# A change to a kernel

A Trainium2 kernel in raw Bass. Each change is traced through the code before it is run; then its result is given, and at the end why.

## The inputs

From the reference program:

~~~python
D_MODEL = 1024
BATCH = 1
SEQ = 256
DEPTH = 2
MLA_HEADS = 6
MLA_Q_RANK = 384
MLA_KV_RANK = 256
MLA_NOPE = 64
MLA_ROPE = 32
MLA_QK = MLA_NOPE + MLA_ROPE
MLA_V = 64
DIFF_HEADS = 4
DIFF_QK = 64
DIFF_V = 2 * DIFF_QK
GQA_HEADS = 6
GQA_KV_HEADS = 2
GQA_GROUP = GQA_HEADS // GQA_KV_HEADS
GQA_DIM = 64
GRID_W = 64
Q_BLOCK = 128
ROPE_THETA = 10000.0
EPS = 1e-6
FFN_HIDDEN = -(-(8 * D_MODEL) // (3 * 256)) * 256
IN_SIZES = [
    MLA_Q_RANK, MLA_KV_RANK, MLA_ROPE,
    DIFF_HEADS * 2 * DIFF_QK, DIFF_HEADS * 2 * DIFF_QK, DIFF_HEADS * DIFF_V,
    GQA_HEADS * GQA_DIM, GQA_KV_HEADS * GQA_DIM, GQA_KV_HEADS * GQA_DIM,
]
IN_WIDTH = sum(IN_SIZES)
IN_OFFSETS = [int(v) for v in np.cumsum(IN_SIZES)[:-1]]
MIX_WIDTH = MLA_HEADS * MLA_V + DIFF_HEADS * DIFF_V + GQA_HEADS * GQA_DIM
HEAD_DIM = 64
NA_HEADS = 8
NA_WIDTH = NA_HEADS * HEAD_DIM
NA_KH_MAX = 8
NA_KW = 16
NA_QCOLS = 16
NA_KCOLS = NA_QCOLS + NA_KW
SW_HEADS = 8
SW_KV_HEADS = 2
SW_WINDOW = 128
def setup_inputs(seed=0):
    out = dict(first_inputs(seed))
    for name, value in second_inputs(seed + 1).items():
        if name != "x":
            out[name + "_2"] = value
    return out
def setup_inputs(seed=0):
    import zlib
    import numpy as np
    out = dict(_drawn_inputs(seed))
    spreads = {}
    factors = {'mla_q_norm': 8.0,
     'mla_kv_norm': 8.0,
     'mla_q_gain': 8.0,
     'mla_k_gain': 8.0,
     'diff_q_gain': 4.109,
     'diff_k_gain': 3.832,
     'diff_out_gain': 4.325,
     'gqa_q_gain': 8.0,
     'gqa_k_gain': 8.0,
     'ffn_norm': 3.022,
     'emb_ln_g_2': 7.748,
     'emb_ln_b_2': 7.743,
     'b_gate_2': 34.288,
     'na_rpb_2': 8.0,
     'sw_sink_2': 64.0}
    for name, (base, spread) in spreads.items():
        noise = np.random.default_rng([zlib.crc32(name.encode()), seed]).standard_normal(out[name].shape)
        drawn = base * np.exp(spread * noise) if base else spread * noise
        out[name] = __import__('jax').numpy.asarray(drawn.astype(out[name].dtype))
    for name, factor in factors.items():
        out[name] = (out[name] * factor).astype(out[name].dtype)
    return out
~~~

## The kernel

This version passes the check below. Parts that the changes do not touch are left out, as marked.

~~~python
import math
from contextlib import ExitStack
import numpy as np
import concourse.bass as bass
from concourse import mybir
F32 = mybir.dt.float32
F32R = mybir.dt.float32r
I32 = mybir.dt.int32
U32 = mybir.dt.uint32
ALU = mybir.AluOpType
ACT = mybir.ActivationFunctionType
AX = mybir.AxisListType
P = 128
S = 256
TB = S // P
D = 1024
KD = D // P
LAYERS = 2
# ... lines 19 to 23 left out
MH, MQR, MKVR, MNOPE, MROPE, MV = 6, 384, 256, 64, 32, 64
MQK = MNOPE + MROPE
DH, DQ = 4, 64
DV = 2 * DQ
GH, GKV, GD = 6, 2, 64
C_CQ, C_CKV = 0, MQR
C_KR = C_CKV + MKVR
C_DQ = C_KR + MROPE
C_DK = C_DQ + 2 * DH * DQ
C_GQ = C_DK + 2 * DH * DQ
C_GK = C_GQ + GH * GD
C_GV = C_GK + GKV * GD
C_DV = C_GV + GKV * GD
W_IN1 = C_DV + DH * DV
MIX = MH * MV + DH * DV + GH * GD
O_ORDER = [3, 4, 5, 6, 0, 1, 2, 7, 8, 9]
FF1 = 2816
HD = 64
# ... lines 42 to 60 left out
def chunks_in1():
    return [(C_CQ, MQR), (C_CKV, MKVR + MROPE), (C_DQ, 2 * DH * DQ), (C_DK, 2 * DH * DQ), (C_DV, DH * DV),
            (C_GQ, GH * GD), (C_GK, 2 * GKV * GD)]
# ... lines 64 to 66 left out
def halves_of(width):
    return 2 if width == 256 else 4
# ... lines 69 to 76 left out
N_NA = W_NA // P
# ... lines 78 to 102 left out
A_H = 0
A_QA = A_H + TB * W_IN1
A_KV = A_QA + TB * MH * MQK
A_KA = A_KV + TB * MH * (MNOPE + MV)
A_MLA = A_KA + TB * MH * MQK
A_T3 = A_MLA + TB * MH * (MQK + MROPE)
A_END = A_T3 + TB * DV
N_QK1 = 2 * DH + GH // GKV + 1
N_QK = N_QK1 + 2 * MH - 2 * DH
# ... lines 112 to 118 left out
N_MAP1 = 2 * DH + GH + MH
N_MAP2 = NH + SH
B_BT = B_SS + 2 * TB * S
NBT = 5
# ... lines 123 to 127 left out
ROPEW = 2 * (MQK + DQ + GD)
F_MQ, F_MK, F_DQ, F_DK, F_GQ, F_GK = 0, MQK, 2 * MQK, 2 * MQK + DQ, 2 * MQK + 2 * DQ, 2 * MQK + 2 * DQ + GD
R_G, R_GS, R_OG, R_LAM = 0, ROPEW, 2 * ROPEW, 2 * ROPEW + DV
ROWV = R_LAM + 4 * DQ
CG_ATTN, CG_FFN, CG_Q, CG_KV = 0, KD, 2 * KD, 2 * KD + MQR // P
CGW = CG_KV + MKVR // P
# ... lines 134 to 148 left out
    def at(self, d=0):
        return self.base + (self.n + d)
# ... lines 151 to 158 left out
def wait(e, sem, value):
    if not isinstance(value, int) or value > 0:
        e.wait_ge(sem, value)
# ... lines 162 to 169 left out
def build(nc, A):
    ctx = ExitStack()
    with ctx:
# ... lines 173 to 183 left out
        O = sb("O", [P, TB, MIX])
# ... lines 185 to 192 left out
        colg = sb("colg", [P, LAYERS, CGW])
# ... lines 194 to 197 left out
        bank = [ctx.enter_context(nc.psum_tensor(f"bank{i}", [P, 512], F32)) for i in range(8)]
        XS = O[:, :, 0:D]
        H = arena[:, A_H:A_QA].rearrange("p (t n) -> p t n", t=TB)
        QA = arena[:, A_QA:A_KV].rearrange("p (t n) -> p t n", t=TB)
        KV = arena[:, A_KV:A_KA].rearrange("p (t n) -> p t n", t=TB)
        KA = arena[:, A_KA:A_MLA].rearrange("p (t n) -> p t n", t=TB)
# ... lines 204 to 206 left out
        BT = arena[:, B_BT:B_T].rearrange("p (b t n) -> p b t n", b=NBT, t=TB)
# ... lines 208 to 223 left out
        sc_mla = arena[:, A_MLA:A_T3]
        t3 = arena[:, A_T3:A_END]
        hT_hi, hT_lo = x_hi[:, KD:KD + 2, :], x_lo[:, KD:KD + 2, :]
        at = [0]
# ... lines 228 to 246 left out
        og_col = sm(1)
# ... lines 248 to 257 left out
        w_used = sem("w_used")
# ... lines 259 to 281 left out
        acc_act = sem("acc_act")
        acc_dve = sem("acc_dve")
        qk_src = sem("qk_src")
        qk_full = sem("qk_full")
        qk_hi = sem("qk_hi")
        qk_lo = sem("qk_lo")
# ... lines 288 to 306 left out
        og_full, og_done = sem("og_full"), sem("og_done")
# ... lines 308 to 327 left out
        def split_hi(e, st, d):
# ... lines 329 to 331 left out
            wait(e, w_used, st.done(d) - SPLIT)
# ... lines 333 to 342 left out
        class Eng:
            def __init__(self, e, kind):
# ... lines 345 to 347 left out
                self.acc = Count()
# ... lines 349 to 351 left out
                self.qks, self.qk = Count(), Count()
# ... lines 353 to 384 left out
        def tp_stage(E, src, blocks, k0, gain=None, parts=1, banks=(4, 5, 6, 7)):
            e = E.e
            E.pairs = (blocks + 1) // 2
            for b0 in range(0, blocks, 2):
# ... lines 389 to 392 left out
                if E.kind == "pe":
                    wait(e, tp_lo, E.tp.at(1 - len(banks)))
# ... lines 395 to 399 left out
                elif E.kind == "act":
# ... lines 401 to 403 left out
                    else:
                        for b in range(nb):
                            i = nc.scalar.activation(x_hi[:, k0 + b0 + b, :], pb[:, b * S:(b + 1) * S], ACT.Copy,
                                                     scale=gain[:, b0 + b:b0 + b + 1])
# ... lines 408 to 424 left out
        def rsqrt(E, at, n):
            if E.kind == "pool":
                E.e.wait_ge(ms_ready, E.rs.at(1))
                r = slice(at, at + n)
                E.e.tensor_tensor(rs[:, r], ms[:, r], half_c[:, r], ALU.pow).then_inc(rs_ready, 1)
            E.rs.n += 1
# ... lines 431 to 451 left out
        def gemm_cols(E, width, evac_act, evac_dve, fresh=False, aside=None, kn=KD):
            e = E.e
            b = 4 + 2 * (E.acc.n % 2)
            per = HALF // width if kn == KD else 1
            nh = kn // per
            if width == 288 or width == 384:
                nh, per = kn // 2, 2
            if E.kind == "pe":
                wait(e, acc_act, E.acc.at(1 - 2))
                wait(e, acc_dve, E.acc.at(1 - 2))
            for hx in range(nh):
                if fresh:
                    need(E, hx * per)
                def use(wh, wl, hx=hx):
                    stride = HALF // per
                    for j in range(per):
                        k = hx * per + j
                        w = slice(j * stride, j * stride + width)
                        for tb in range(TB):
                            t = slice(tb * P, (tb + 1) * P)
                            i = mm3(e, bank[b + tb][:, 0:width], x_hi[:, k, t], x_lo[:, k, t], wh[:, w], wl[:, w],
# ... lines 473 to 477 left out
            if E.kind == "act":
                e.wait_ge(w_used, E.st.done(-1))
                evac_act(bank[b]).then_inc(acc_act, 1)
            if E.kind == "dve":
                e.wait_ge(w_used, E.st.done(-1))
                evac_dve(bank[b + 1]).then_inc(acc_dve, 1)
            E.acc.n += 1
        def gemm_rows(E, nh, k0, b0=0):
# ... lines 486 to 497 left out
        def scalar_rows(E, fn, b0=0):
# ... lines 499 to 507 left out
        def scales(at, n, d):
            return rs[:, at:at + TB * n].rearrange("p (t h) -> p t h", t=TB).unsqueeze(3).to_broadcast([P, TB, n, d])
        def head_squares(E, x, n, d, at, y):
            e = E.e
            E.link(e.tensor_tensor(heads_view(y, n, d), x, x, ALU.mult))
            E.link(e.tensor_reduce(ms[:, at:at + TB * n], y.rearrange("p (m d) -> p m d", d=d), AX.X, ALU.add))
        def mean_ready(E, at, n, d):
            E.e.tensor_scalar(ms[:, at:at + n], ms[:, at:at + n], 1.0 / d, EPS, ALU.mult, ALU.add).then_inc(ms_ready, 1)
# ... lines 516 to 525 left out
        def pair_of(blk, n=2, w=P):
            return qk_t[0:w, blk:blk + n, :], qk_l[0:w, blk:blk + n, :]
        def unit(E, bk, dst, srcs, w=P, scale=1.0, gains=None, lag=1):
            e = E.e
            hi, lo = dst
            nb = len(srcs)
            pb = bank[bk][0:w, 0:nb * S]
            p3 = pb.rearrange("p (b n) -> p b n", n=S)
            if E.kind == "pe":
                wait(e, qk_lo, E.qk.at(1 - lag))
                for b, src in enumerate(srcs):
                    for tb in range(TB):
                        i = e.transpose(pb[:, b * S + tb * P:b * S + (tb + 1) * P], src(tb), ident[:, :])
                i.then_inc(qk_full, 1)
            if E.kind == "act":
                e.wait_ge(qk_full, E.qk.at(1))
                if gains is None:
                    i = nc.scalar.mul(hi, p3, scale)
                else:
                    for b in range(nb):
                        i = nc.scalar.activation(hi[:, b, :], p3[:, b, :], ACT.Copy, scale=gains[:, b:b + 1])
                i.then_inc(qk_hi, 1)
            if E.kind == "dve":
                e.wait_ge(qk_hi, E.qk.at(1))
                if gains is None:
                    i = e.scalar_tensor_tensor(lo, p3, scale, hi.bitcast(F32), ALU.mult, ALU.subtract)
                else:
                    for b in range(nb):
                        i = e.scalar_tensor_tensor(lo[:, b, :], p3[:, b, :], gains[:, b:b + 1],
                                                   hi[:, b, :].bitcast(F32), ALU.mult, ALU.subtract)
                i.then_inc(qk_lo, 1)
            E.qk.n += 1
            if bk == 2:
                E.b2 = E.qk.at()
        def attention(E, maps, aside, act_copies=False, units=None, lag=1):
            e = E.e
            M = len(maps)
# ... lines 563 to 566 left out
                n = sum(by_act(j) == by_act(m) for j in range(m + 1))
                return (pt_act, E.pa.at(n)) if by_act(m) else (pt_dve, E.pd.at(n))
            def copy(m):
                g = E.map.at(m)
                e.wait_ge(pt_full, g + 1)
                wait(e, o_full, g + 1 - 2)
                src = bank[2][:, :].rearrange("p (k n) -> p k n", k=TB)
                if E.kind == "act":
                    nc.scalar.copy(PT[:, m % 2, :, :], src).then_inc(pt_act, 1)
# ... lines 576 to 585 stand in the diff
                    copy(m)
                m = step
                if m < M:
                    a = maps[m]
                    sbk = bank[m % 2]
                    g = E.map.at(m)
                    sc2 = slice(2 * (m % 4), 2 * (m % 4) + 2)
                    if E.kind == "pe":
                        wait(e, p_ready, g + 1 - 2)
                        e.wait_ge(a.get("made", qk_lo), a["ready"]())
# ... lines 596 to 602 left out
                    if E.kind == "dve":
                        e.wait_ge(s_full, g + 1)
                        if "bias" in a:
                            a["bias_wait"](E)
                            wait(e, p_ready, g + 1 - 2)
# ... lines 608 to 617 left out
                        e.tensor_scalar(negm[:, sc2], mx[:, sc2], -a["scale"], None, ALU.mult).then_inc(mx_done, 1)
                    if E.kind == "act":
                        e.wait_ge(mx_done, g + 1)
                        wait(e, pt_full, g + 1 - 2)
                        if "sink" in a:
                            nc.scalar.activation(esink[:, sc2], negm[:, sc2], ACT.Exp, bias=a["sink"], scale=1.0)
                        for tb in range(TB):
                            src = SS[:, m % 2, tb, :] if "bias" in a else sbk[:, tb * S:(tb + 1) * S]
                            j = 2 * (m % 4) + tb
                            i = nc.scalar.activation(PP[:, m % 2, tb, :], src, ACT.Exp, bias=negm[:, j:j + 1],
                                                     scale=a["scale"], accum_out=psum_[:, j:j + 1])
                        i.then_inc(p_ready, 1)
                m = step - lag
                if 0 <= m < M:
                    g = E.map.at(m)
                    tbk = bank[2]
                    if E.kind == "pe":
# ... lines 635 to 637 left out
                        wait(e, qk_lo, E.b2)
# ... lines 639 to 645 left out
                m = step - lag - 1
                if 0 <= m < M:
                    a = maps[m]
                    g = E.map.at(m)
                    w = a["width"]
                    ob = O_BANK
                    sc2 = slice(2 * (m % 4), 2 * (m % 4) + 2)
                    if E.kind == "pe":
                        if m == 0:
                            wait(e, acc_act, values)
                            wait(e, acc_dve, values)
                        e.wait_ge(*copied(m))
                        wait(e, o_done, g)
# ... lines 659 to 663 left out
                    if E.kind == "dve":
# ... lines 665 to 667 left out
                        if a.get("minus"):
                            E.link(e.tensor_scalar(rsum[:, sc2], rsum[:, sc2], nlam[:, 0:1], None, ALU.mult))
                        e.wait_ge(o_full, g + 1)
                        src = ob[:, 0:TB * w].rearrange("p (t n) -> p t n", t=TB)
                        r = rsum[:, sc2].unsqueeze(2).to_broadcast([P, TB, w])
                        if a.get("minus"):
                            tt = t3[:, 0:TB * w].rearrange("p (t n) -> p t n", t=TB)
                            E.link(e.tensor_tensor(tt, src, r, ALU.mult))
                            i = e.tensor_tensor(a["out"], a["out"], tt, ALU.add)
# ... lines 677 to 685 stand in the diff
            E.pd.n += sum(not by_act(m) for m in range(M))
            E.map.n += M
        def add_to_x(E, alpha, banks):
            e = E.e
            if E.kind == "dve":
                for c in range(2):
                    for tb in range(TB):
                        x = X[:, tb, c * 512:(c + 1) * 512]
                        i = e.scalar_tensor_tensor(x, x, alpha, banks[2 * tb + c][:, :], ALU.mult, ALU.add)
# ... lines 695 to 698 left out
        def copy_act(dst):
            return lambda b: nc.scalar.copy(dst, b)
        def first_layer(E, l):
            e = E.e
            if E.kind == "dve":
# ... lines 704 to 706 left out
                for j in range(2):
                    a = R_LAM + 2 * j * DQ
                    i = e.tensor_tensor_reduce(t1[:, 0:DQ], rowv[:, a:a + DQ], rowv[:, a + DQ:a + 2 * DQ], 1.0, 0.0,
# ... lines 710 to 722 left out
            norm_transposes(E, colg[:, l, CG_ATTN:CG_ATTN + KD], (0, 1, 2, 3))
            nd, ng = 2 * DH, GH + GKV
            at_q, at_k, at_g = 0, TB * nd, 2 * TB * nd
# ... lines 726 to 728 left out
            b_gq, b_cq = 2 * nd // 2, 2 * nd // 2 + gg + 1
            def columns(c, n):
                return H[:, :, c:c + n]
            def four(c, h, d):
                return columns(c, h * d).rearrange("p t (h d) -> p t h d", h=h)
            def blk(src, c, n=P):
                return lambda tb: src[:, tb, c:c + n]
            def evacuated():
                if E.kind == "dve":
                    e.wait_ge(acc_act, E.acc.at())
                    drain_dve(E)
            def rotate(part, c, f, at):
                x = four(c, 8, 64)
                if part == 0:
                    if E.kind == "dve":
                        evacuated()
                        head_squares(E, x, 8, 64, at, t1)
                        mean_ready(E, at, TB * 8, 64)
                    rsqrt(E, at, TB * 8)
                elif E.kind == "dve" and part == 1:
                    E.link(turned(E, x, 8, f, [(0, DQ)], heads_view(t1, 8, 64), heads_view(t2, 8, 64), 0))
                    E.link(e.tensor_tensor(t1, t1, t2, ALU.add))
                elif E.kind == "dve" and part == 2:
                    need_rs(E)
                    e.tensor_tensor(x, heads_view(t1, 8, 64), scales(at, 8, 64), ALU.mult).then_inc(qk_src, 1)
                if part == 2:
                    E.qks.n += 1
            def latent_squares():
                if E.kind == "dve":
                    evacuated()
                    for j, (c, n) in enumerate(((C_CQ, MQR), (C_CKV, MKVR))):
                        for tb in range(TB):
                            m = at_l + 2 * j + tb
                            E.link(e.tensor_tensor_reduce(t1[:, 0:n], H[:, tb, c:c + n], H[:, tb, c:c + n],
# ... lines 763 to 784 stand in the diff
                    e.wait_ge(qk_lo, E.qk.at())
                    e.transpose(bank[0][:, 0:P], rowv[:, R_OG:R_OG + DV], ident[:, :]).then_inc(og_full, 1)
                if E.kind == "act":
                    e.wait_ge(og_full, l + 1)
                    nc.scalar.mul(og_col, bank[0][:, 0:1], 1.0 - lambda_init).then_inc(og_done, 1)
            def chunk(j, aside):
                c, n = chunks_in1()[j]
                def scale_act(b):
                    if c == 0:
                        need_scale(E)
                    return nc.scalar.mul(H[:, 0, c:c + n], b[:, 0:n], rsx[:, 0:1])
                def scale_dve(b):
                    if c == 0:
                        need_scale(E)
                    return e.tensor_scalar(H[:, 1, c:c + n], b[:, 0:n], rsx[:, 1:2], None, ALU.mult)
                gemm_cols(E, n, scale_act, scale_dve, fresh=c == 0, aside=aside)
            def latent_rows(kn, n, b0, tiles, dst, j, aside):
                if E.kind == "act":
                    need_rs(E)
                if E.kind == "pe":
                    e.wait_ge(qk_lo, E.qk.at())
                    if b0 == 4:
                        wait(e, acc_act, E.acc.at())
                        wait(e, acc_dve, E.acc.at())
# ... lines 809 to 818 left out
                E.acc.n += 1
                if E.kind in ("act", "dve"):
                    e.wait_ge(w_used, E.st.done(-1))
                for c in range(2):
                    if E.kind == "act":
                        i = nc.scalar.mul(dst[:, 0, c * n:(c + 1) * n], bank[b0 + 2 * c][:, 0:n], rs[:, j:j + 1])
                    if E.kind == "dve":
                        i = e.tensor_scalar(dst[:, 1, c * n:(c + 1) * n], bank[b0 + 2 * c + 1][:, 0:n],
                                            rs[:, j + 1:j + 2], None, ALU.mult)
                if E.kind == "act":
                    i.then_inc(acc_act, 1)
                if E.kind == "dve":
                    i.then_inc(acc_dve, 1)
# ... lines 832 to 865 stand in the diff
                if E.kind == "dve":
                    y = sc_mla[:, 0:TB * MH * MQK]
                    z = sc_mla[:, TB * MH * MQK:TB * MH * (MQK + MROPE)]
                    q4 = QA.rearrange("p t (h d) -> p t h d", h=MH)
                    k4 = KA.rearrange("p t (h d) -> p t h d", h=MH)
                    kn = KV.rearrange("p t (h d) -> p t h d", h=MH)[:, :, :, 0:MNOPE]
                    kr = columns(C_KR, MROPE).unsqueeze(2)
                    nq_, yk = TB * MH, y[:, 0:TB * MH * MNOPE]
                    yq, zq = heads_view(y, MH, MQK), heads_view(z, MH, MROPE)
                    if step == 0:
                        evacuated()
                        head_squares(E, q4, MH, MQK, 0, y)
                    if step == 1:
                        head_squares(E, kn, MH, MNOPE, nq_, yk)
# ... lines 880 to 883 left out
                        E.link(e.tensor_tensor(m, m, ssk.unsqueeze(2).to_broadcast([P, TB, MH]), ALU.add))
                        mean_ready(E, 0, 2 * nq_, MQK)
                    if step == 2:
                        E.link(turned(E, q4, MH, F_MQ, [(MNOPE, MROPE)], yq, zq, MNOPE))
                        E.link(e.tensor_tensor(yq[:, :, :, MNOPE:MQK], yq[:, :, :, MNOPE:MQK], zq, ALU.add))
                    if step == 3:
                        need_rs(E)
                        E.link(e.tensor_tensor(q4, yq, scales(0, MH, MQK), ALU.mult))
                    if step == 4:
# ... lines 893 to 895 left out
                        E.link(e.tensor_tensor(heads_view(yk, MH, MNOPE), kn,
                                               over_heads(CT[:, :, F_MK:F_MK + MNOPE], MH), ALU.mult))
                        E.link(e.tensor_tensor(kr1, kr1, kr2, ALU.add))
                    if step == 5:
                        e.tensor_tensor(k4[:, :, :, 0:MNOPE], heads_view(yk, MH, MNOPE), scales(nq_, MH, MNOPE), ALU.mult)
                        kb = kr1.rearrange("p (t h d) -> p t h d", t=TB, h=1)
                        for tb in range(TB):
                            r = rs[:, nq_ + tb * MH:nq_ + (tb + 1) * MH].unsqueeze(2).to_broadcast([P, MH, MROPE])
                            i = e.tensor_tensor(k4[:, tb, :, MNOPE:MQK], kb[:, tb].to_broadcast([P, MH, MROPE]), r,
                                                ALU.mult)
                        i.then_inc(qk_src, 1)
                        drain_dve(E)
                if step == 1:
                    rsqrt(E, 0, 2 * TB * MH)
                if step == 5:
                    E.qks.n += 1
            def grouped(part, c, h, f, at):
                x = four(c, h, GD)
                n = TB * h * GD
                y, z = sc_mla[:, 0:n], sc_mla[:, n:2 * n]
                if part == 0:
                    if E.kind == "dve":
                        evacuated()
                        head_squares(E, x, h, GD, at, y)
                        mean_ready(E, at, TB * h, GD)
                    rsqrt(E, at, TB * h)
                elif E.kind == "dve" and part == 1:
                    E.link(turned(E, x, h, f, [(0, GD // 2), (GD // 2, GD // 2)], heads_view(y, h, GD),
                                  heads_view(z, h, GD), 0))
                    E.link(e.tensor_tensor(y, y, z, ALU.add))
                elif E.kind == "dve" and part == 2:
                    need_rs(E)
                    i = e.tensor_tensor(x, heads_view(y, h, GD), scales(at, h, GD), ALU.mult)
                    i.then_inc(qk_src, 1)
# ... lines 930 to 947 stand in the diff
                c, n = chunks_in1()[j]
                per = HALF // n if n == 256 else 2
                for hx in range(KD // per):
                    def use(wh, wl, hx=hx):
                        for i2 in range(per):
                            k = hx * per + i2
                            w = slice(i2 * (HALF // per), i2 * (HALF // per) + n)
                            for tb in range(TB):
# ... lines 956 to 961 left out
                E.acc.n += 1
                if E.kind in ("act", "dve"):
                    e.wait_ge(w_used, E.st.done(-1))
                if E.kind == "act":
                    nc.scalar.mul(H[:, 0, c:c + n], bank[b][:, 0:n], rsx[:, 0:1]).then_inc(acc_act, 1)
                if E.kind == "dve":
                    e.tensor_scalar(H[:, 1, c:c + n], bank[b + 1][:, 0:n], rsx[:, 1:2], None, ALU.mult).then_inc(
                        acc_dve, 1)
            def out_half(n):
                def use(wh, wl):
                    k = O_ORDER[n]
                    for tb in range(TB):
                        t = slice(tb * P, (tb + 1) * P)
                        for c in range(2):
                            w = slice(c * 512, (c + 1) * 512)
                            i = mm3(e, bank[4 + 2 * tb + c][:, :], x_hi[:, k, t], x_lo[:, k, t], wh[:, w], wl[:, w],
                                    n == 0, n == H_O - 1)
                    return i
                if E.kind == "pe":
                    e.wait_ge(qk_lo, E.qk.at())
                    if n == 0:
                        e.wait_ge(acc_act, E.acc.at())
                        e.wait_ge(acc_dve, E.acc.at())
                E.half_step(use)
            def out_unit(bk, k, n, map_end, scale=1.0, lag=1):
                if E.kind == "pe":
                    e.wait_ge(o_done, E.map.at(map_end))
                unit(E, bk, (x_hi[:, k:k + n, :], x_lo[:, k:k + n, :]), [blk(O, (k + i) * P) for i in range(n)],
                     scale=scale, lag=lag)
            ready, made = {}, {}
            def units(step, ask=False):
                if ask:
                    return step in (15, 17, 19, 21)
                if 6 <= step < 6 + MH:
                    h = step - 6
                    if E.kind == "pe":
                        e.wait_ge(qk_src, made["mla"])
# ... lines 999 to 1022 stand in the diff
                    out_unit(2, 2, 1, 2 * DH + 6)
                if step == 19:
                    out_unit(2, 7, 1, 2 * DH + 8)
                if step == 21:
                    out_unit(2, 8, 1, 2 * DH + 10)
            gq, gkv = column_halves(5, 4), column_halves(6, 6)
# ... lines 1029 to 1052 stand in the diff
            maps = []
            for h in range(DH):
# ... lines 1055 to 1061 stand in the diff
                maps.append(dict(q=(place(2 * h), 0, MQK), k=(place(2 * h + 1), 0, MQK), scale=MQK ** -0.5, width=MV,
                                 ready=lambda h=h: ready[h],
                                 v=lambda kb, h=h: KV[:, kb, h * P + MNOPE:(h + 1) * P],
                                 out=O[:, :, h * MV:(h + 1) * MV]))
            for h in range(GH):
                kv = h // gg
                maps.append(dict(q=(b_gq + h % gg, kv * 64, kv * 64 + 64), k=(b_gq + gg, kv * 64, kv * 64 + 64),
                                 scale=GD ** -0.5, width=GD, ready=lambda: ready[MH],
                                 v=lambda kb, kv=kv: H[:, kb, C_GV + kv * GD:C_GV + (kv + 1) * GD],
# ... lines 1071 to 1078 stand in the diff
            norm_transposes(E, colg[:, l, CG_FFN:CG_FFN + KD], (0, 1))
            if l + 1 < LAYERS:
                pool_tables(E, l + 1)
            else:
                pool_ln(E, 0)
            tail = ffn(E, FF1 // FC, TB, scaled=True)
            if l + 1 == LAYERS:
                return tail
            tail(False)
# ... lines 1088 to 1090 left out
        def ffn(E, nc_, tbs, t0=0, hook=None, scaled=False, chain=0, enter=None):
# ... lines 1092 to 1102 left out
            def gu_half(hx, fresh=False, t0=t0, b0=0, free=False):
# ... lines 1104 to 1112 left out
                if E.kind == "pe" and hx == 0 and not free:
                    wait(e, h_ready, E.ff.at())
# ... lines 1115 to 1148 left out
            def act_mul(b0=0):
                n = E.ff.at(1)
                if E.kind == "act":
                    e.wait_ge(w_used, E.st.done(-1))
                    for tb in range(tbs):
                        i = nc.scalar.activation(SIL[:, tb, :], bank[b0 + tb][:, 0:FC], ACT.Silu,
                                                 scale=rsx[:, tb:tb + 1] if scaled else 1.0)
# ... lines 1156 to 1219 left out
            if enter is not None:
                def part(tb, hx, wh, wl):
# ... lines 1222 to 1228 left out
                enter(part)
# ... lines 1230 to 1311 left out
        def ln_scale(E, tb):
# ... lines 1313 to 1315 left out
            if E.kind == "act":
# ... lines 1317 to 1320 left out
                nc.scalar.activation(msx[:, one], ssx[:, one], ACT.Identity, bias=eps_c,
                                     scale=1.0 / D).then_inc(ln_ms, 1)
# ... lines 1323 to 1361 left out
        def crossing(E, alpha, tail, part):
# ... lines 1363 to 1382 left out
            def halves(tb, hs):
                for h in hs:
# ... lines 1385 to 1387 left out
                    i = part(tb, h, w_hi[:, s % SPLIT, :], w_lo[:, s % SPLIT, :])
                    if tb == 1:
                        i.then_inc(w_used, 1)
            if E.kind == "pe" and part is not None:
# ... lines 1392 to 1396 left out
            if E.kind != "pe" and part is not None:
# ... lines 1398 to 1401 left out
            if part is not None:
# ... lines 1403 to 1417 left out
        def second_mixer(E, l, enter):
# ... lines 1419 to 1440 left out
            def projected(b0, blk, scale):
                for _ in rows_halves(b0):
                    pass
                if E.kind in ("act", "dve"):
                    if E.kind == "act":
                        e.wait_ge(w_used, E.st.done(-1))
                    for j in range(2):
                        hi, lo = pair_of(blk + 2 * j, 2)
                        src = bank[b0 + j][:, :].rearrange("p (b n) -> p b n", n=S)
                        if E.kind == "act":
                            nc.scalar.mul(hi, src, scale).then_inc(proj_hi, 1)
                        else:
                            e.wait_ge(proj_hi, n_proj + blk // 2 + j + 1)
                            e.scalar_tensor_tensor(lo, src, scale, hi.bitcast(F32), ALU.mult,
                                                   ALU.subtract).then_inc(proj_lo, 1)
            def token_halves(b0, c, n):
# ... lines 1457 to 1471 left out
                E.acc.n += 1
                if E.kind in ("act", "dve"):
                    e.wait_ge(w_used, E.st.done(-1))
                if E.kind == "act":
                    nc.scalar.copy(H2[:, 0, at:at + n], bank[b0][:, 0:n]).then_inc(acc_act, 1)
                if E.kind == "dve":
                    e.tensor_copy(H2[:, 1, at:at + n], bank[b0 + 1][:, 0:n]).then_inc(acc_dve, 1)
# ... lines 1479 to 1487 left out
            def values_out():
                E.acc.n += 1
                if E.kind in ("act", "dve"):
                    e.wait_ge(w_used, E.st.done(-1))
                if E.kind == "act":
                    nc.scalar.copy(H2[:, 0, 0:W_NA], bank[4][:, :]).then_inc(acc_act, 1)
                if E.kind == "dve":
                    e.tensor_copy(H2[:, 1, 0:W_NA], bank[5][:, :]).then_inc(acc_dve, 1)
# ... lines 1496 to 1517 left out
            def rotary():
                if E.kind == "dve":
                    e.wait_ge(acc_act, E.acc.at())
# ... lines 1521 to 1536 left out
                    e.engine_nop().then_inc(qk_src, 1)
                E.qks.n += 1
            def turned_unit(bk, j, n):
                if E.kind == "pe":
                    e.wait_ge(qk_src, E.qks.at())
                unit(E, bk, pair_of(2 * N_NA + j, n),
                     [lambda tb, c=W_NA + (j + i) * P: H2[:, tb, c:c + P] for i in range(n)],
                     scale=HD ** -0.5 if j < sg else 1.0, lag=2)
            def pair_unit(bk, p):
                if E.kind == "pe":
                    e.wait_ge(o_done, maps_before + 2 * p + 2)
                unit(E, bk, pair_of(p, 1), [lambda tb: O[:, tb, p * P:(p + 1) * P]], lag=2)
            def branch_half(banks, k, first, last, full=None):
                def use(wh, wl):
                    for bk in banks:
                        for j in (0, 1):
                            b = 2 * (bk % 4) + j
                            w = slice(b * P, (b + 1) * P)
                            i = both3(bank[bk][:, j * S:(j + 1) * S], wh[:, w], wl[:, w], OT_hi[:, k, :],
                                      OT_lo[:, k, :], first and j == 0, last and j == 1)
                        if full is not None and bk != banks[-1]:
# ... lines 1558 to 1560 left out
            def na_half(k):
                if E.kind == "pe" and k == 0:
                    e.wait_ge(qk_lo, E.qk.at())
                    e.wait_ge(gate_raw, n_gate + N_GATE)
                branch_half((6, 7, 4, 5), k, k == 0, k == N_NA - 1)
            def sw_half(k):
                if E.kind == "pe":
                    e.wait_ge(qk_lo, E.qk.at())
# ... lines 1569 to 1595 left out
            def out_half(k):
                if E.kind == "pe":
                    e.wait_ge(yg_lo, (KD // 2) * l + k // 2 + 1)
                    if k == 0:
                        e.wait_ge(na_gated, l + 1)
                def use(wh, wl):
                    for tb in range(TB):
                        i = out_part(tb, k, wh, wl)
                    return i
                E.half_step(use)
# ... lines 1606 to 1628 left out
            def fill(step):
                if step < 3:
                    next(sw_q)
                if step in (4, 5):
                    if step == 4 and E.kind == "pe":
                        wait(e, acc_act, E.acc.at())
                        wait(e, acc_dve, E.acc.at())
# ... lines 1636 to 1638 left out
                if 6 <= step < 14:
                    c = (step - 6) // 2
                    if step % 2 == 0 and E.kind == "pe":
                        e.wait_ge(qk_lo, E.qk.at())
                        wait(e, gate_raw, n_gate + 4 * c - 4)
# ... lines 1644 to 1647 left out
                    if step == 7:
                        turned_unit(4, sg, 1)
                        turned_at.append(E.qk.at())
# ... lines 1651 to 1676 left out
            maps = []
            for h in range(NH):
# ... lines 1679 to 1682 left out
                maps.append(dict(q=(j, p0, p0 + 64), k=(N_NA + j, p0, p0 + 64), scale=1.0,
                                 width=HD, bias=BT[:, h % (NBT - 1)], bias_wait=bias_wait,
                                 v=lambda kb, h=h: H2[:, kb, h * HD:(h + 1) * HD],
                                 made=proj_lo, ready=lambda: n_proj + N_NA,
                                 out=O[:, :, h * HD:(h + 1) * HD]))
            for h in range(SH):
                kv = h // sg
                maps.append(dict(q=(NH + h % sg, kv * 64, kv * 64 + 64), k=(NH + sg, kv * 64, kv * 64 + 64),
                                 scale=1.0, width=HD, bias=BT[:, NBT - 1], bias_wait=lambda E: None,
                                 sink=sinkb[:, h:h + 1],
                                 v=lambda kb, kv=kv: H2[:, kb, W_H2 - P + kv * HD:W_H2 - P + (kv + 1) * HD],
                                 ready=lambda: turned_at[0],
                                 out=O[:, :, W_NA + h * HD:W_NA + (h + 1) * HD]))
            if E.kind == "dve":
                e.wait_ge(bg_in, (l + 1) * 32)
            attention(E, maps, fill)
# ... lines 1699 to 1703 left out
            for k in range(4):
                out_half(k)
# ... lines 1706 to 1801 left out
        def select(E, e_col, part, buf):
            e = E.e
            if E.kind == "dve":
                for tb in range(TB):
                    pos = POS[:, tb * XW:(tb + 1) * XW][:, e_col]
                    e.tensor_scalar(SE[:, tb, :], iota[:, part * P:(part + 1) * P], pos, None, ALU.is_equal)
# ... lines 1808 to 1811 left out
        def gather_piece(E, p, buf, out=bank[2][:, 2 * P:4 * P]):
# ... lines 1813 to 1840 left out
        def scatter(E, buf, first=False, last=False):
            e = E.e
            for tb in range(TB):
                for c in range(2):
                    for part in (YE_hi, YE_lo):
                        i = e.matmul(sum_bank[2 * tb + c][:, :], SET[:, buf, tb * P:(tb + 1) * P],
                                     part[:, c * 512:(c + 1) * 512], start=first and part is YE_hi,
                                     stop=last and part is YE_lo, skip_group_check=True)
            if last:
                i.then_inc(sc_full, 1)
        def experts(E, part):
            e = E.e
            pieces = KD // 2 + 2
            if E.kind == "act" and part == 0:
                n = 2 * D // S + 2
                nc.scalar.mul(qk_t[:, 0:n, :], iota[:, :].unsqueeze(1).to_broadcast([P, n, S]), 0.0).then_inc(ye_zero, 1)
            if E.kind == "pe" and part == 0:
                e.wait_ge(ye_zero, 1)
                scatter(E, 1, first=True)
            select(E, slice(0, 1), part, 0)
            banks = (0, 4, 5, 2, 5, 2)
            for p in range(pieces):
                n = part * pieces + p + 1
                out = bank[banks[p]][:, 2 * P:4 * P]
                if E.kind == "pe":
                    if p == 0:
                        e.wait_ge(se_ready, part * (NE + 1) + 1)
                        if part:
# ... lines 1869 to 1879 left out
            if E.kind == "pe":
                e.wait_ge(xe_lo, part * pieces + KD // 2)
            s0 = E.st.s
            if part == 0:
# ... lines 1884 to 1894 left out
        def expert(E, part, buf, n, nxt):
            e = E.e
            pieces = KD // 2 + 2
            def hook(step):
                if step == 0:
                    select(E, nxt, part, 1 - buf)
                    if E.kind == "pe":
                        e.wait_ge(ye_ready, n - 1)
                        scatter(E, 1 - buf)
                        e.wait_ge(se_ready, n + (part + 1))
# ... lines 1905 to 1922 left out
        def program(E):
# ... lines 1924 to 1942 left out
            def entering(tail, alpha):
                return lambda part: crossing(E, alpha, tail, part)
# ... lines 1945 to 1989 left out
        consts = [(ident[:, :], "ident"), (iota[:, :], "iota"),
                  (router[:, :, :], "router"), (colg[:, :, :], "colg"), (iota8, "iota8"),
# ... lines 1992 to 1995 left out
        def _(sp):
            sp.dma_start(X[:, :, :], A["x"].rearrange("(t p) n -> p t n", p=P)).then_inc(x_in, 16)
            for dst, name in consts:
# ... lines 1999 to 2001 left out
                sp.dma_start(dst, src).then_inc(c_in, 16)
            stream = A["stream"]
            def load(slot, group, part):
                src = stream[group, :, part * HALF:(part + 1) * HALF]
# ... lines 2006 to 2162 left out
~~~

## The check

Each version is built for the chip and then run in the instruction-level simulator with its race detector on. The run must end, and the outputs must be finite and agree with the reference within bounds. A version can fail by a data race, a semaphore race, a deadlock, NaN or inf, wrong values, a read of memory that it has not written, or a refusal by the build. The simulator fills memory that was never written with NaN and refuses most reads of bytes that still belong to an earlier tile.

## Change 1, to the kernel above

~~~diff
--- before.py
+++ after.py
@@ -576,10 +576,6 @@
                 else:
                     e.tensor_copy(PT[:, m % 2, :, :], src).then_inc(pt_dve, 1)
             values = E.acc.at()
-            if E.kind == "pe" and "made" not in maps[0]:
-                e.wait_ge(qk_lo, E.qk.at())
-                wait(e, acc_act, values)
-                wait(e, acc_dve, values)
             for step in range(M + lag + 1):
                 m = step - lag
                 if 0 <= m < M and E.kind == "act" and by_act(m):
@@ -677,9 +673,11 @@
                         else:
                             i = e.tensor_tensor(a["out"], src, r, ALU.mult)
                         i.then_inc(o_done, 1)
+                if units and not units(step, True):
+                    units(step)
                 aside(step)
-                if units:
-                    if E.kind == "pe" and lag <= step < M + lag and units(step, True):
+                if units and units(step, True):
+                    if E.kind == "pe" and step < M + lag:
                         e.wait_ge(*copied(step - lag))
                     units(step)
             E.pa.n += sum(by_act(m) for m in range(M))
@@ -763,22 +761,23 @@
                                                           1.0 / n, EPS, ALU.mult, ALU.add, ms[:, m:m + 1]))
                     e.engine_nop().then_inc(ms_ready, 1)
                 rsqrt(E, at_l, 4)
-            def latent_blocks():
-                if E.kind == "pe":
+            def latent_blocks(which):
+                if E.kind == "pe" and which == 0:
                     e.wait_ge(tp_lo, E.tp.at())
                     e.wait_ge(acc_act, E.acc.at())
                     e.wait_ge(acc_dve, E.acc.at())
                 places = [(pair_of(b_cq), 0, 2), (pair_of(b_cq + 2, 1), 2, 1),
                           ((x_hi[:, KD:KD + nk, :], x_lo[:, KD:KD + nk, :]), nq, nk)]
-                for dst, j, n in places:
-                    g = CG_Q + j
-                    unit(E, 2 + E.qk.n % 2, dst, [blk(H, C_CQ + (j + i) * P) for i in range(n)],
-                         gains=colg[:, l, g:g + n], lag=2)
-            def diff_blocks(c, b0):
+                dst, j, n = places[which]
+                g = CG_Q + j
+                unit(E, 2 + which % 2, dst, [blk(H, C_CQ + (j + i) * P) for i in range(n)],
+                     gains=colg[:, l, g:g + n], lag=2)
+            def diff_blocks(j, q):
+                c, b0 = (C_DQ, 0) if q else (C_DK, DH)
                 if E.kind == "pe":
-                    e.wait_ge(qk_src, E.qks.at())
-                for j in range(0, DH, 2):
-                    unit(E, 2 + E.qk.n % 2, pair_of(b0 + j), [blk(H, c + (j + i) * P) for i in range(2)], lag=2)
+                    e.wait_ge(qk_src, diff_made[q])
+                unit(E, 3 if q else 2, pair_of(b0 + j), [blk(H, c + (j + i) * P) for i in range(2)], lag=2)
+                diff_ready[j // 2] = E.qk.at()
             def gain_column():
                 if E.kind == "pe":
                     e.wait_ge(tab_in, (l + 1) * 48)
@@ -832,34 +831,42 @@
             def beside_dq(hx):
                 if hx == 0:
                     latent_squares()
-                if hx == 1:
-                    latent_blocks()
-                if hx == 2:
+                else:
+                    latent_blocks(hx - 1)
+            def beside_dk(hx):
+                if hx == 0:
                     gain_column()
-            def beside_dk(hx):
                 if hx < 3:
                     rotate(hx, C_DQ, F_DQ, at_q)
+                if hx == 2:
+                    diff_made[1] = E.qks.at()
             def beside_uq(hx):
-                rotate(hx, C_DK, F_DK, at_k)
+                if hx == 1:
+                    rotate(0, C_DK, F_DK, at_k)
+            def beside_ukv(hx):
+                rotate(hx + 1, C_DK, F_DK, at_k)
+                if hx == 1:
+                    diff_made[0] = E.qks.at()
             def beside_dv(hx):
-                if hx == 2:
-                    if E.kind == "pe":
-                        e.wait_ge(acc_act, E.acc.at())
-                        e.wait_ge(acc_dve, E.acc.at())
-                    diff_blocks(C_DK, DH)
+                if hx == 1 and E.kind == "pe":
+                    e.wait_ge(acc_act, E.acc.at())
+                    e.wait_ge(acc_dve, E.acc.at())
+                if hx:
+                    diff_blocks(hx // 3 * 2, hx % 2)
             def nothing(hx):
                 pass
             chunk(0, nothing)
             chunk(1, nothing)
             chunk(2, beside_dq)
+            diff_made, diff_ready = {}, {}
             chunk(3, beside_dk)
-            diff_blocks(C_DQ, 0)
             latent_rows(nq, MH * MQK // 2, 4, pair_of(b_cq, nq), QA, at_l, beside_uq)
             if E.kind == "pe":
                 e.wait_ge(og_done, l + 1)
             latent_rows(nk, MH * (MNOPE + MV) // 2, 0, (x_hi[:, KD:KD + nk, :], x_lo[:, KD:KD + nk, :]), KV, at_l + 2,
-                        nothing)
+                        beside_ukv)
             chunk(4, beside_dv)
+            diff_blocks(2, 0)
             def place(n):
                 return b_cq + n if b_cq + n < N_QK else b_cq + n - N_QK
             def latent_heads(step):
@@ -930,18 +937,20 @@
                     drain_dve(E)
                 if part == 2:
                     E.qks.n += 1
-            def diff_norm(part):
-                x = O[:, :, MH * MV:MH * MV + DH * DV].rearrange("p t (h d) -> p t h d", h=DH)
-                y = sc_mla[:, 0:TB * DH * DV]
+            def diff_norm(h0, part):
+                n = DH // 2
+                at = h0 * TB
+                x = O[:, :, MH * MV + h0 * DV:MH * MV + (h0 + n) * DV].rearrange("p t (h d) -> p t h d", h=n)
+                y = sc_mla[:, 0:TB * n * DV]
                 if part == 0:
                     if E.kind == "dve":
                         drain_dve(E)
-                        head_squares(E, x, DH, DV, 0, y)
-                        mean_ready(E, 0, TB * DH, DV)
-                    rsqrt(E, 0, TB * DH)
+                        head_squares(E, x, n, DV, at, y)
+                        mean_ready(E, at, TB * n, DV)
+                    rsqrt(E, at, TB * n)
                 elif E.kind == "dve":
                     need_rs(E)
-                    e.tensor_tensor(x, x, scales(0, DH, DV), ALU.mult).then_inc(qk_src, 1)
+                    e.tensor_tensor(x, x, scales(at, n, DV), ALU.mult).then_inc(qk_src, 1)
                 if part == 1:
                     E.qks.n += 1
             def column_halves(j, b):
@@ -999,24 +1008,28 @@
                         if step == 8:
                             e.wait_ge(acc_act, E.acc.at())
                             e.wait_ge(acc_dve, E.acc.at())
-                    bk = 6 if step < 8 else 4 + step % 2
-                    unit(E, bk, pair_of(place(2 * h), 2, MQK), [blk(QA, h * MQK, MQK), blk(KA, h * MQK, MQK)], w=MQK)
+                    bk = 6 + step % 2 if step < 8 else 4 + step % 2
+                    unit(E, bk, pair_of(place(2 * h), 2, MQK), [blk(QA, h * MQK, MQK), blk(KA, h * MQK, MQK)], w=MQK,
+                         lag=2)
                     ready[h] = E.qk.at()
+                if step == 11:
+                    if E.kind in ("act", "dve"):
+                        e.wait_ge(og_done, l + 1)
+                    if E.kind == "pe":
+                        e.wait_ge(qk_src, made["diff01"])
+                        e.wait_ge(acc_act, E.acc.at())
+                        e.wait_ge(acc_dve, E.acc.at())
+                    out_unit(6, 3, 2, 2 * DH, scale=og_col[:, 0:1], lag=2)
                 if step == 12 or step == 13:
                     j = 2 * (step - 12)
                     if E.kind == "pe":
                         e.wait_ge(qk_src, made["gq" if j == 0 else "gk"])
-                    unit(E, 4 + step % 2, pair_of(b_gq + j), [blk(H, C_GQ + (j + i) * P) for i in range(2)])
+                    unit(E, 4 + step % 2, pair_of(b_gq + j), [blk(H, C_GQ + (j + i) * P) for i in range(2)], lag=2)
                     ready[MH] = E.qk.at()
                 if step == 13:
-                    if E.kind in ("act", "dve"):
-                        e.wait_ge(og_done, l + 1)
                     if E.kind == "pe":
-                        e.wait_ge(qk_src, made["diff"])
-                        e.wait_ge(acc_act, E.acc.at())
-                        e.wait_ge(acc_dve, E.acc.at())
-                    for j in range(2):
-                        out_unit(6 + j, 3 + 2 * j, 2, 2 * DH, scale=og_col[:, 0:1])
+                        e.wait_ge(qk_src, made["diff23"])
+                    out_unit(7, 5, 2, 2 * DH, scale=og_col[:, 0:1], lag=2)
                 if step == 15:
                     out_unit(2, 0, 2, 2 * DH + 4)
                 if step == 17:
@@ -1029,24 +1042,30 @@
             def fill(step):
                 if step in (0, 2, 4, 6, 7):
                     next(gq, None)
-                if step in (8, 10, 11):
+                if step in (8, 9, 10):
                     if step == 8 and E.kind == "pe":
-                        e.wait_ge(qk_lo, E.qk.at())
+                        e.wait_ge(qk_lo, ready[1])
                     next(gkv, None)
-                if step >= 15:
-                    out_half(step - 15)
+                if step >= 14:
+                    out_half(step - 14)
                 if step < 6:
                     latent_heads(step)
                     made["mla"] = E.qks.at()
+                if step == 6:
+                    diff_norm(0, 0)
+                if step == 7:
+                    diff_norm(0, 1)
+                    made["diff01"] = E.qks.at()
                 if step in (7, 8, 9):
                     grouped(step - 7, C_GQ, GH, F_GQ, at_g)
                     made["gq"] = E.qks.at()
+                if step == 10:
+                    diff_norm(DH // 2, 0)
                 if step == 11:
-                    diff_norm(0)
+                    diff_norm(DH // 2, 1)
+                    made["diff23"] = E.qks.at()
                     grouped(0, C_GK, GKV, F_GK, at_g + TB * GH)
                 if step == 12:
-                    diff_norm(1)
-                    made["diff"] = E.qks.at()
                     grouped(1, C_GK, GKV, F_GK, at_g + TB * GH)
                     grouped(2, C_GK, GKV, F_GK, at_g + TB * GH)
                     made["gk"] = E.qks.at()
@@ -1055,7 +1074,7 @@
                 for c in range(2):
                     o = MH * MV + h * DV
                     maps.append(dict(q=(h, c * 64, c * 64 + 64), k=(DH + h, c * 64, c * 64 + 64),
-                                     scale=DQ ** -0.5, width=DV, minus=c == 1, ready=lambda n=E.qk.at(): n,
+                                     scale=DQ ** -0.5, width=DV, minus=c == 1, ready=lambda h=h: diff_ready[h // 2],
                                      v=lambda kb, h=h: H[:, kb, C_DV + h * DV:C_DV + (h + 1) * DV],
                                      out=O[:, :, o:o + DV]))
             for h in range(MH):
@@ -1071,8 +1090,7 @@
                                  out=O[:, :, MH * MV + DH * DV + h * GD:MH * MV + DH * DV + (h + 1) * GD]))
             attention(E, maps, fill, act_copies=True, units=units, lag=2)
             out_unit(2, 9, 1, 0)
-            for n in (8, 9):
-                out_half(n)
+            out_half(9)
             if E.kind == "dve":
                 e.wait_ge(w_used, E.st.done(-1))
             add_to_x(E, 1.0, bank[4:8])
~~~

### Trace

1. The diff by hunk.
 - `attention` start: PE loses its waits on `qk_lo`, `acc_act`, `acc_dve`.
 - Step tail: `units` runs before `aside`, except on asked steps (15, 17, 19, 21).
 - `latent_blocks(which)`: one unit per call, banks 2, 3, 2. `diff_blocks(j, q)`: one unit per call, bank 3 for q and 2 for k, filling `diff_ready`.
 - `beside_*`: latent units go to chunk 2 hx 1–3, the gain column (bank 0) to chunk 3. DK rotation is spread over uq and ukv, and diff units over chunk 4 hx 1–3 plus one after.
 - `diff_norm(h0, part)`: two heads, `ms`/`rs` at `h0 * TB`, smaller `sc_mla` scratch.
 - `units`: lag 2, banks 6, 7, then 4/5; out units for blocks 3–4 at step 11 and 5–6 at step 13.
 - `fill`: gkv at 8, 9, 10; `out_half` from step 14; diff norms at 6, 7, 10, 11.
 - Maps read `diff_ready[h // 2]`; one `out_half(9)` follows the loop.

2. Latent blocks. Chunk 2 has width 512. The `wh` slices reach column 1024, so HALF is 1024, `per` is 2 and hx runs 0..3. hx 1, 2, 3 give which 0, 1, 2, which is all three. Only which 0 waits `tp_lo` and the acc counts, but PE is in order, so the later two inherit them. Bank 2 returns at which 2, and lag 2 requires unit 0's `qk_lo` first. Closed.

3. Gain column in bank 0. It waits `qk_lo` and `tab_in`, and PE still waits `og_done, l + 1` before ukv writes banks 0–3. Closed.

4. DK rotation. uq takes hx 1 → part 0; ukv takes hx 0, 1 → parts 1, 2. For this every k block must be one half. uq needs 576 columns per k and ukv 768, so neither fits two in 1024; nq = 3 and nk = 2 give the trips needed. The loop is left out, but the old `beside_uq` needed three trips of it. Part 0 waits `E.acc.at()` = 4 chunks, DK included. DVE's evacuations read `rs` at `at_l`, covered by its `need_rs` in chunk 3 part 2.

5. Diff units. hx 1 → (0, q), 2 → (0, k), 3 → (2, q), then (2, k). Banks 3, 2, 3, 2 alternate under lag 2. At hx 1 PE waits acc for ukv, so banks 0–3 are evacuated. `diff_ready[0]` ends after unit 2 and `diff_ready[1]` after unit 4. Heads 0, 1 use blocks 0, 1 and 4, 5; heads 2, 3 the others. Unit 4 sets `E.b2`, and the first probability transpose at step 2 waits for it. Step 3's PV follows that on PE, so the last bank 3 unit is also finished. Closed.

6. The removed waits: what did they protect besides q and k? The V columns of chunk 4 are still covered by the `if m == 0:` acc waits in the PV stage, which occurs at step 3 (lag 2). But `fill(0)` calls `next(gq, None)` at step 0, with `gq = column_halves(5, 4)`, whose evacuation lines name `bank[b]` and `bank[b + 1]`: banks 4 and 5.

7. Which banks did chunk 4 use? `b = 4 + 2 * (E.acc.n % 2)`. Counting from the first layer's start at 0: chunks 0–3 take n = 0–3 (banks 4, 6, 4, 6), uq is n = 4, ukv n = 5, and chunk 4 is n = 6, so b = 4. Its accumulator is banks 4 and 5, evacuated by ACT (`acc_act`) and DVE (`acc_dve`) after `w_used` reaches its last half. The counter's start is not printed; zero is the natural reading for layer 0.

8. Does PE wait for that evacuation before gq's first matmul? After chunk 4, PE runs:
 - `diff_blocks(2, 0)`: `qk_src >= diff_made[0]`, plus lag 2, i.e. unit 2's `qk_lo`;
 - map 0 scores: `p_ready` for an old value, and `qk_lo >= diff_ready[0]`, also unit 2;
 - `units(0)`: nothing;
 - `fill(0)`: gq's first half.
Unit 2 is issued at chunk 4 hx 2. On ACT and DVE it stands before the chunk's evacuation, so it proves nothing about that. Only unit 4 follows the evacuation on those queues, and PE first waits for unit 4 at step 2.

9. Could `column_halves` itself wait? Its lines before the matmul loop are printed and contain none. Lines 956–961 are six lines, and must hold the token slice, the `mm3` call with its wrapped arguments, the return, the half step and the yield. That shape leaves little place for an acc wait. Elsewhere such waits are explicit: `gemm_cols`, `latent_rows` for `b0 == 4`, `out_half` n = 0, `units` step 8.

10. Could the weight split order it? `half_step` and the body of `split_hi` are left out. If the split of gq's first half stands after both evacuations on their queues, it would order them by accident. The visible wait `st.done(d) - SPLIT` shows SPLIT buffers, which lets a split run ahead of its use. This stays the one unseen escape. Without it, PE writes banks 4 and 5 while ACT and DVE read the same bank and quadrants. The Trainium skill's PSUM page says the hardware neither arbitrates nor stalls there, and requires a semaphore guard by bank.

11. Remaining unit banks. Step 6 → 6, 7 → 7, 8 → 4, 9 → 5, 10 → 4, 11 → 5 then 6, 12 → 4, 13 → 5 then 7. Lag 2 covers each reuse. gq's fifth `next`, at step 7, evacuates; `units(8)` waits that acc. gkv writes banks 6/7 at steps 8–9 after `ready[1]` (both units done) and evacuates at 10; step 11 waits acc. Closed.

12. Block reuse. `place(4)` wraps to block 0 at step 8, after maps 0–3; blocks 2, 3 are rewritten at step 9, after map 7's scores at step 7; 4–7 at steps 10, 11. ACT writes after `qk_full`, which follows those matmuls on PE. `x_hi` 3–4 are rewritten at step 11, after gkv's last matmul at step 9.

13. Diff norm. Map 3's output is added by DVE at step 6 before `aside(6)`, and map 7's at step 10, each followed by `drain_dve`. `sc_mla` is free of `grouped` at both times (its parts run 7–9, then 11–12). `ms` columns 0–3 and 4–7 stay clear of `at_g` = 32. `made["diff01"]` is set at 7 and read at 11; `made["diff23"]` at 11 and read at 13.

14. Output halves. M = 20 gives steps 0..22, so n = 0..8 run at 14..22 and 9 after. k = 0, 1, 2, 7, 8 are made at 15, 15, 17, 19, 21 and used at 18, 19, 20, 21, 22. No cycle of waits appears.

15. Weighing: index, count and block checks close. The one open access is gq's first matmul into banks 4 and 5 at step 0, whose only printed guard against chunk 4's evacuation was deleted. The surviving acc wait comes three steps later. A data race on PSUM is forecast, subject to the hidden split order.

Verdict before the run: it fails with a data race (chance of passing: 27 in 100).

### Result

The version failed with a data race.

~~~text
PsumBankConflict: PSUM bank conflict (core 0): Activation READ(bank4) and the earlier PE WRITE(bank4) both use PSUM bank 4, partitions 0-31, and nothing orders them: the earlier instruction is PE instruction #352 and engine Activation is only synchronized with PE instructions through #339.
Prior Instruction I-2700 :  PE Matmult out=[dt.float32@bank4_set:[[512, 128], [1, 384]]] in=[dt.float32r@w_hi_set+1024:[[4096, 128], [1, 384]], dt.float32r@x_lo_set:[[2560, 128], [1, 128]]] start_tensor_calc=False stop_tensor_calc=False tile_size=(128, 128) tile_position=(0, 0) 
Current Instruction I-18110 : ACT Activation wait:S[w_used]>=25 out=[dt.float32@arena_set+2336:[[11328, 128], [1, 512]]] in=[dt.float32@bank4_set:[[512, 128], [1, 512]], 0, dt.float32@small_set+257:[[720, 128], [1, 1]], 0] func=ActivationFunctionType.Identity  update:S[acc_act]++1
~~~

## Trying a fix

Step 8 found this. The Activation read of bank4 into arena+2336, which is `C_DV`, is chunk 4's evacuation; the 384-wide PE #352 is gq's first half. PE needs both chunk 4 `acc` counts before `next(gq, None)` at step 0; the fence belongs there, leaving the early scores unfenced.

~~~diff
--- before.py
+++ after.py
@@ -1042,4 +1042,7 @@
             def fill(step):
                 if step in (0, 2, 4, 6, 7):
+                    if step == 0 and E.kind == "pe":
+                        e.wait_ge(acc_act, E.acc.at())
+                        e.wait_ge(acc_dve, E.acc.at())
                     next(gq, None)
                 if step in (8, 9, 10):
~~~

At step 0 `E.acc.at()` still ends with chunk 4, since `column_halves` counts only at its evacuation. ACT and DVE evacuate before their attention code, needing only weight halves PE has already used, so no wait cycle appears. Banks 4 and 5 are then free whatever the split order. The remaining risk is a later fault in the moved units, diff norms or the second layer, hidden by this early stop; the bank and block recount finds none. Chance of passing: 82 in 100.

The patched version passed the check.

The run confirms that both waits in `fill` at step 0 end the race and that no further fault shows; the patched version was not run on a chip. The patch cures the fault: PE now waits for both chunk 4 evacuations before `gq`'s first matmul. It gives up only the overlap of that half, and of the PE work queued behind it, with those evacuations; the other hunks of the change stay. No other printed place calls for the same mend.

## Why change 1 failed

The deleted `wait(e, acc_act, values)` and `wait(e, acc_dve, values)` at the head of `attention` protected this access in the passing kernel. The same gap for DVE on bank 5 is likely; the message does not name it.

The rule is from the Trainium skill's PSUM page: two engines' accesses to one bank and quadrant need a semaphore. The hardware does not arbitrate, so a chip is exposed to a collision error and lost values (not run).

The trace in hindsight. Steps 6 to 8 decided it: removed waits, chunk 4 in banks 4 and 5, `gq` at step 0.

Step 7's assumed zero start fits the message: bank 4 shows that the count at chunk 4 is even, and the awaited 25 is 4+4+4+4+3+2+4, the halves through chunk 4, which leaves none before chunk 0 of the first layer. Step 9 guessed at left-out lines; the race shows that no effective `acc_act` wait is hidden there, and says nothing of `acc_dve`. Step 10's open escape, a split ordered after both evacuations, is closed for ACT: the matmul reads `w_hi_set+1024`, consistent with slot 1 of four (25 mod 4) already split while chunk 4's evacuation was pending. The trace named no second fault, and the patched version's pass supports steps 11 to 14 in the simulator.

To carry over. When a wait at the head of a routine is removed because its visible consumer has another wait, list every side task issued before that later wait, and check which PSUM banks its first matmul overwrites and whether their evacuation is awaited.
